# A change to a kernel

A Trainium2 kernel in raw Bass. Each change is traced through the code before it is run; then its result is given, and at the end why.

## The inputs

From the reference program:

~~~python
D_MODEL = 1024
BATCH = 1
SEQ = 256
DEPTH = 1
HEAD_DIM = 64
NSA_HEADS = 8
NSA_KV_GROUPS = 2
NSA_HPG = NSA_HEADS // NSA_KV_GROUPS
NSA_WIDTH = NSA_HEADS * HEAD_DIM
NSA_KV_WIDTH = NSA_KV_GROUPS * HEAD_DIM
CMP_LEN = 32
CMP_STRIDE = 16
CMP_HIDDEN = 2 * HEAD_DIM
SLC_BLOCK = 64
SLC_TOPN = 16
WINDOW = 512
MOBA_HEADS = 8
MOBA_WIDTH = MOBA_HEADS * HEAD_DIM
MOBA_BLOCK = 256
MOBA_TOPK = 3
TOTAL_HEADS = NSA_HEADS + MOBA_HEADS
Q_CHUNK = 32
RMS_EPS = 1e-6
COL_WIDTHS = (NSA_WIDTH, 6 * NSA_KV_WIDTH, 3 * NSA_HEADS, NSA_WIDTH, 3 * MOBA_WIDTH, MOBA_WIDTH, 2 * D_MODEL)
IN_COLS = NSA_WIDTH + 6 * NSA_KV_WIDTH + 3 * NSA_HEADS + NSA_WIDTH + 3 * MOBA_WIDTH + MOBA_WIDTH + 2 * D_MODEL
GRID_W = 64
CTX_LEN = 256
H_A = 8
KV_A = 2
G_A = H_A // KV_A
DH_A = 64
WINDOW_2 = 128
BLOCK = 128
BAND = BLOCK + 2 * WINDOW_2
H_B = 8
NOPE_B = 64
ROPE_B = 32
V_B = 64
Q_RANK = 384
KV_RANK = 256
MLA_SCALE = (NOPE_B + ROPE_B) ** -0.5
W_QA = H_A * DH_A
W_KA = KV_A * DH_A
def setup_inputs(seed=0):
    out = dict(first_inputs(seed))
    for name, value in second_inputs(seed + 1).items():
        if name != "x":
            out[name + "_2"] = value
    return out
def setup_inputs(seed=0):
    import zlib
    import numpy as np
    out = dict(_drawn_inputs(seed))
    spreads = {}
    factors = {'cmp_pe_k': 8.0,
     'ctx_2': 4.127,
     'b_mod_2': 8.0,
     'norm_attn_2': 8.0,
     'norm_ffn_2': 8.0,
     'sink_2': 8.0,
     'q_norm_2': 8.0,
     'kv_norm_2': 8.0,
     'w_q_up_2': 4.202}
    for name, (base, spread) in spreads.items():
        noise = np.random.default_rng([zlib.crc32(name.encode()), seed]).standard_normal(out[name].shape)
        drawn = base * np.exp(spread * noise) if base else spread * noise
        out[name] = __import__('jax').numpy.asarray(drawn.astype(out[name].dtype))
    for name, factor in factors.items():
        out[name] = (out[name] * factor).astype(out[name].dtype)
    return out
~~~

## The kernel

This version passes the check below. Parts that the changes do not touch are left out, as marked.

~~~python
from contextlib import ExitStack
import numpy as np
import concourse.bass as bass
from concourse import mybir
F32 = mybir.dt.float32
F32R = mybir.dt.float32r
ALU = mybir.AluOpType
ACT = mybir.ActivationFunctionType
AX_X = mybir.AxisListType.X
P = 128
S = 256
TOK = S // P
D = 1024
KC = D // P
HD = 64
EPS = 1e-6
FAR = 1e30
# ... lines 18 to 21 left out
CMPW = 16
# ... lines 23 to 28 left out
HB, NOPE, ROPE, QK = 8, 64, 32, 96
MLA_SCALE = float(QK) ** -0.5
# ... lines 31 to 34 left out
STREAM = (["W0", "W1", "W2", "W3", "W4", "M0", "WC", "W5", "M1", "W6", "M2", "W7", "M3", "W8", "M4", "W9", "M5",
# ... lines 36 to 41 left out
SECOND = STREAM.index("WA")
LATE = {"KU0": 0, "X2": 1, "X1": 0, "X0": 1, "QU": 0, "KU1": 1, "OUT0": 2, "OUT1": 3}
EXPERT_CYCLE = [0, 1, 4, 5, 6, 7, 2, 3, 8]
def buffer_of(n):
    if n >= N_DENSE:
        return EXPERT_CYCLE[(n - N_DENSE) % len(EXPERT_CYCLE)]
    return n % 2 if n < SECOND else LATE.get(STREAM[n], (1, 4, 0)[(n - SECOND) % 3])
BUFFER = [buffer_of(n) for n in range(len(STREAM))]
TURN = [BUFFER[:n + 1].count(BUFFER[n]) for n in range(len(STREAM))]
SPLIT = [n for n in STREAM if n in ("WA", "WB", "WO0", "WO1") or n != "W0" and n[0] in "WX" and n[1:].isdigit()]
WIDTH = {"W2": 280, "X2": 416}
DENSE = ["xT00", "xT01", "xT10", "xT11", "qa0", "qa1", "kvc", "kvs", "va0", "va1", "qb0", "qb1",
# ... lines 54 to 74 stand in the diff
            "X0": "xa10", "QU": "qu11", "KU1": "xkv11", "OUT0": "ou10", "OUT1": "ou11"}
NSA, WIN, MOBA = range(3)
# ... lines 77 to 82 stand in the diff
          "ckv01": [("high", 3), ("low", 3)]}
SQUARES = ["x0", "x1", "wo00", "cc0", "cc1", "wo10", "wo01", "x00", "x01", "wo11", "x10", "x11", "q0", "kv0", "q1", "kv1",
           "ou00", "ou01", "ou10", "ou11", "f00", "f01", "f10", "f11"]
def squared(name):
    return SQUARES.index(name) + 1
def schedule():
# ... lines 89 to 97 stand in the diff
        if name in MOD_AFTER:
            out.append(("mod", MOD_AFTER[name]))
        if name in ROUND_AFTER:
            r = ROUND_AFTER[name]
            if r < len(UNITS):
                out.append(("score", r))
            if 0 <= r - 1 < len(UNITS):
                out.append(("turn", r - 1))
            if 0 <= r - 2:
                out.append(("pv", r - 2))
        if name == "cO1":
            out.append(("ya", 0))
        if name == "gA11":
            out.append(("yb", 0))
        if name == "wa11":
            out.append(("context", 0))
# ... lines 114 to 117 left out
def build(nc, A, out):
    ctx = ExitStack()
    with ctx:
        def sem(name):
            return ctx.enter_context(nc.semaphore(name))
# ... lines 123 to 143 left out
        sp = sb("sp", 1536)
        pt = sb("pt", 1536)
        lat = sb("lat", 2176)
        ident = sb("ident", P)
        modr = sb("modr", 1536)
# ... lines 149 to 151 left out
        def view(tensor, start, cols, pattern=None, **sizes):
            v = tensor[:, start:start + cols]
            return v.rearrange(pattern, **sizes) if pattern else v
# ... lines 155 to 238 left out
        kwin = view(vv, 0, 512)
        rt = view(sp, 0, 1280, "p (i d) -> p i d", i=2)
# ... lines 241 to 243 left out
        qwT = view(pt, 0, 1024, "p (j s) -> p j s", j=4)
# ... lines 245 to 247 left out
        lcT = view(lat, 1280, 512, "p (c s) -> p c s", c=2)
        qmT = turned[:, :].rearrange("p (h s) -> p h s", h=HB)
# ... lines 250 to 256 stand in the diff
        pick = view(lat, 0, 512, "p (j q) -> p j q", j=4)
        nfin = gG
        xs = view(tz, 0, 2048, "p (g c s) -> p g c s", g=2, c=KC)
        oh = view(modr, 0, 1024, "p (t s) -> p t s", t=TOK)
        ohv = view(pt, 0, 1024, "p (t s) -> p t s", t=TOK)
        ohT = view(qk, 4096, 1024, "p (g s) -> p g s", g=NG)
        hE = view(sp, 0, 512)
        hA = view(sp, 512, 512)
        hT = view(sp, 1024, 512)
        yE = view(pt, 0, 1024)
# ... lines 267 to 273 left out
        sink = tiny(8)
# ... lines 275 to 289 left out
        mx2 = tiny(32)
        nm2 = tiny(32)
        sm2 = tiny(32)
        sk2 = tiny(32)
        rc2 = tiny(32)
# ... lines 295 to 298 left out
        affT = view(pt, 1024, 256)
        work = view(pt, 1280, 256)
        top8 = tiny(8)
        msk = view(sp, 0, 256)
        cum = view(sp, 256, 256)
        zer = view(sp, 512, 256)
        partial = view(sp, 768, 256, "p (t s) -> p t s", t=TOK)
        bank = [ctx.enter_context(nc.psum_tensor(f"bank{i}", [P, 512], F32)) for i in range(8)]
        DB = [bank[i] for i in (0, 1, 3, 4, 5, 6, 7, 2)]
        MB = bank[2]
        SB = bank[3:5]
        TB = bank[5:7]
# ... lines 311 to 316 stand in the diff
        e_used = sem("e_used")
        d_ready = [sem(f"d_ready{i}") for i in range(8)]
# ... lines 319 to 328 left out
        wmask_in = sem("wmask_in")
# ... lines 330 to 349 left out
        masked = sem("masked")
# ... lines 351 to 367 left out
        u_scores = sem("u_scores")
        u_masked = sem("u_masked")
        u_neg = sem("u_neg")
        u_exp = sem("u_exp")
        u_turn = sem("u_turn")
        u_turned_a = sem("u_turned_a")
        u_turned_v = sem("u_turned_v")
        u_pv = sem("u_pv")
        u_out = sem("u_out")
# ... lines 377 to 382 stand in the diff
        aff_ready = sem("aff_ready")
        slots_ready = sem("slots_ready")
# ... lines 385 to 405 left out
        def kept(eng, name):
            eng.wait_ge(d_free[BANK_OF[name]], USE_OF[name])
# ... lines 408 to 423 left out
        def released(eng, name):
            if name in SPLIT:
                eng.wait_ge(split_v, 4 * SPLIT.index(name) + 4)
# ... lines 427 to 430 left out
            else:
                group, part = name[1:].split(".")
                eng.wait_ge(e_used, 12 * int(group) + 4 * "GUD".index(name[0]) + int(part) + 1)
# ... lines 434 to 441 left out
        def mla_turned(name):
            i = 2 * int(name[2])
            return {"qm": qmT, "kx": kmT[:, :, S:2 * S], "kc": kmT[:, :, 0:S]}[name[:2]][0:QK, i:i + 2, :]
        def unit_of(u):
            if u < 16:
# ... lines 447 to 453 stand in the diff
                eng.wait_ge(u_turned_v, by_vector)
            else:
                eng.wait_ge(u_turned_a, u + 1 - by_vector)
        def unit_turned(eng, u, copy):
            eng.wait_ge(u_turn, u + 1)
            if u >= 8:
                eng.wait_ge(u_pv, u // 4 - 1)
            _, b, q = unit_of(u)
            return copy(pT[u // 4 % 2][:, b, :, q * P:(q + 1) * P],
                        TB[u % 2][:, :].rearrange("p (i q) -> p i q", i=4))
# ... lines 464 to 469 left out
        def _(eng):
# ... lines 471 to 473 left out
            for n, name in enumerate(STREAM):
# ... lines 475 to 481 left out
                elif b == 4:
                    eng.wait_ge(scores, len(UNITS))
                elif b in (2, 3):
                    filled(eng, LAST_USE[SPLIT[-1]])
                elif b == 5:
                    eng.wait_ge(u_scores, 32)
# ... lines 488 to 513 left out
        def _(eng):
# ... lines 515 to 522 left out
            def copy(dst, src, name=None, scale=1.0):
# ... lines 524 to 528 left out
            def sum_squares(src, k, junk):
                if n_sq[0]:
                    eng.wait_ge(squares, n_sq[0])
                act.activation(junk, src, ACT.Square, accum_out=ss[:, k:k + 1]).then_inc(squares, 1)
                n_sq[0] += 1
            for t in range(TOK):
                eng.wait_ge(x_in[t], 16)
                sum_squares(xn[:, t, :], t, pt[:, 0:D])
            def load_constants():
                for dst, name in constants:
                    eng.dma_start(dst, A[name]).then_inc(const_in, 16)
                eng.dma_start(sink, A["sink"].to_broadcast([P, 8])).then_inc(const_in, 16)
            def turned_mod(name, dst, add, mult):
                filled(eng, name)
                t = int(name[-2])
                for c in range(4):
                    k = 4 + c
# ... lines 546 to 551 stand in the diff
                    name = SPLIT[n]
                    if q == 0:
                        arrived(eng, name)
                    if n:
                        quarter_released(eng, n - 1, q)
                    copy(quarter(weight_parts, name, q), quarter(slot(name), name, q)).then_inc(split_a, 1)
                elif kind == "high":
                    arrived(eng, "X2")
                    quarter_released(eng, X2_SPLIT - 1, n)
                    copy(quarter(weight_parts, "X2", n), quarter(slot("X2"), "X2", n)).then_inc(split_a, 1)
                elif kind == "square":
                    for h in range(2):
                        eng.wait_ge(x1_ready, 2 * n + h + 1)
                        sum_squares(xn[:, n, 512 * h:512 * h + 512], 10 + n if h else 8 + n, sp[:, 0:512])
                elif kind == "score":
                    u = n
                    eng.wait_ge(maxed, u + 1)
                    for b in range(2):
                        for q in range(TOK):
                            k = spn[:, u % 2, b, P * q:P + S * q]
# ... lines 572 to 577 stand in the diff
                    if u >= 2:
                        eng.wait_ge(pvs, u - 1)
                    copy(ptn[:, u % 2, 0, :], TB[0][:, 0:CAUSAL]).then_inc(turned_a, 1)
                elif kind == "dense":
                    name = n
                    if name in ("xT00", "xT01"):
# ... lines 584 to 587 left out
                        for c in range(4 * h, 4 * h + 4):
                            ins = act.activation(u32[:, c, 0:P], D_(name)[:, (c - 4 * h) * P:(c - 4 * h + 1) * P], ACT.Copy,
                                                 scale=gcol[:, c:c + 1])
                        leave(ins, name)
                    elif name == "xT11":
                        for h in range(2):
                            kept(eng, f"xT0{h}")
                            kept(eng, f"xT1{h}")
                            copy(uhigh[:, 4 * h:4 * h + 4, :], u32[:, 4 * h:4 * h + 4, :]).then_inc(high_ready, 1)
# ... lines 597 to 605 left out
                    elif name in ("va0", "va1"):
# ... lines 607 to 610 left out
                        if t == 1:
                            eng.wait_ge(const_in, 16 * (len(constants) + 1))
                            act.activation(ccE, cc, ACT.Tanh, scale=0.5).then_inc(cond_tanh, 1)
# ... lines 614 to 633 left out
                    elif name == "cT":
                        kept(eng, name)
                        act.activation(cE, cH, ACT.Tanh, scale=0.5).then_inc(c_act, 1)
                    elif name == "cS":
                        eng.wait_ge(c_vec, 2)
                        act.activation(cS, cS, ACT.Exp).then_inc(c_act, 1)
# ... lines 640 to 654 left out
                    elif name in ("hT01", "hT11"):
# ... lines 656 to 658 left out
                        copy(uhigh[:, 4:8, t * P:(t + 1) * P], hfull[:, 4:8, t * P:(t + 1) * P]).then_inc(high_ready, 1)
# ... lines 660 to 672 left out
                    elif name[:2] in ("bG", "bF"):
# ... lines 674 to 676 left out
                        if name == "bF1":
                            kept(eng, "modT2")
                            eng.dma_start(modr[:, 0:1024], A["window_mask"]).then_inc(wmask_in, 16)
# ... lines 680 to 689 left out
                    elif name in ("qwT0", "qwT1"):
                        filled(eng, name)
                        t = int(name[3])
                        copy(qwT[:, :, t * P:(t + 1) * P], D_(name)[:, :].rearrange("p (j s) -> p j s", j=4), name,
                             HD ** -0.5)
                    elif name[:2] == "qu":
# ... lines 696 to 698 left out
                        copy(qcat[:, t, :, :].rearrange("p h d -> p (h d)")[:, 480 * h:480 * h + w], D_(name)[:, 0:w], name)
                    elif name[:3] in ("ckv", "xkv"):
# ... lines 701 to 703 left out
                        src = D_(name)[:, :].rearrange("p (h d) -> p h d", h=4)
                        copy(kcat[:, tk, 4 * h:4 * h + 4, 0:NOPE], src[:, :, 0:64])
                        leave(copy(vm[:, tk, 4 * h:4 * h + 4, :], src[:, :, 64:128]), name)
# ... lines 707 to 735 stand in the diff
                    ins = act.activation(xs[:, g % 2, c, :], src[:, c * P:(c + 1) * P], ACT.Identity,
                                         bias=mc[:, 0, 24 + c:25 + c], scale=scl[:, 2, c:c + 1])
                return ins
            def soft(t):
                eng.wait_ge(logit_max, t + 1)
                leave(act.activation(aff[:, t, :], D_(f"ls{t}")[:, 0:E], ACT.Exp, bias=rst[:, t:t + 1],
                                     accum_out=rst[:, 2 + t:3 + t]), f"ls{t}")
# ... lines 743 to 758 left out
            for g in range(NG):
# ... lines 760 to 762 left out
                act.activation(hE, bank[0][:, :], ACT.Tanh, scale=0.5).then_inc(e_tanh, 1)
                if g == 0:
                    eng.wait_ge(side_turn, 1)
                    copy(ohT[:, 0:2, :], bank[2][:, :].rearrange("p (g s) -> p g s", g=2)).then_inc(side_a, 1)
# ... lines 767 to 770 left out
                copy(hT, bank[0][:, :], scale=0.5).then_inc(e_hT, 1)
# ... lines 772 to 774 left out
                copy(yE[:, 0:512], bank[2][:, :]).then_inc(e_y, 1)
            for n, (h, t) in enumerate((h, t) for h in range(2) for t in range(TOK)):
                eng.wait_ge(f_in, n + 1)
                sum_squares(xn[:, t, 512 * h:512 * h + 512], 4 * h + t, sp[:, 0:512])
        @block.gpsimd
        def _(eng):
# ... lines 781 to 787 left out
            pool.memset(view(vc, 3520, 544), 0.0).then_inc(zeroed, 1)
            eng.wait_ge(zeroed, 1)
# ... lines 790 to 799 stand in the diff
                if n == 1:
                    eng.wait_ge(blocks_ready, 2)
                    pool.memset(view(vc, 512, 512), 0.0).then_inc(zeroed, 1)
                    both = [t_.rearrange("p (a b) -> p a b", a=4) for t_ in (tabs[:, 0:8 * CAUSAL], A["moba_table"])]
                    for i in range(2):
                        eng.wait_ge(masked, 6 + 2 * i)
                        eng.dma_start(both[0][:, i::2], both[1][:, i::2]).then_inc(moba_table_in[i], 16)
                if n == 3:
                    kept(eng, "wb11")
# ... lines 809 to 814 left out
        def _(eng):
            pe_ = nc.tensor
            def begin(name):
                if USE_OF[name] >= 2:
                    eng.wait_ge(d_free[BANK_OF[name]], USE_OF[name] - 1)
                return D_(name)
            def turn(dst, src, n=P, m=P):
                return pe_.transpose(dst, src, ident[0:n, 0:n])
# ... lines 823 to 873 left out
            def dense(name):
# ... lines 875 to 895 left out
                elif name[:2] in ("va", "vb", "za", "zb", "gA", "gB"):
                    t = int(name[2])
                    sl = {"va": "W2", "vb": "W5", "za": "W6", "zb": "W7", "gA": "W8", "gB": "W10"}[name[:2]]
                    if name[:2] in ("gA", "gB") and name[3] == "1":
                        sl = {"gA": "W9", "gB": "W11"}[name[:2]]
# ... lines 901 to 992 left out
                elif name[:3] in ("ckv", "xkv"):
                    t, h = int(name[3]), int(name[4])
                    sl = "KU0" if name[0] == "c" else "KU1"
# ... lines 996 to 1021 left out
                elif name[:2] == "xa":
# ... lines 1023 to 1026 left out
                    sl = f"X{h}"
# ... lines 1028 to 1072 left out
            def mod_slot(n):
# ... lines 1074 to 1079 left out
                for k in range(2):
                    for j in range(4):
                        c = n % 4 * 2 + k
                        ins = pe_.matmul(MB[32 * j:32 * j + 32, :], csil[:, c, :], w[:, k, 512 * j:512 * j + 512],
                                         start=(c == 0), stop=(c == KC - 1), tile_position=(0, 32 * j))
                ins.then_inc(mod_used, 1)
            def operands(u):
                kind, j = UNITS[u]
# ... lines 1088 to 1096 stand in the diff
                    q, k = operands(n)
                    if n == 0:
# ... lines 1099 to 1104 left out
                    if n:
                        eng.wait_ge(masked, n)
                    pe_.matmul(SB[0][:, :], q[:, P:S], k.rearrange("p g s -> p (g s)"), start=True, stop=True)
                    pe_.matmul(SB[1][:, 0:S].rearrange("p (g s) -> p g s", g=2), q[:, 0:P], k[:, :, 0:P],
# ... lines 1109 to 1119 left out
                elif kind == "pv":
# ... lines 1121 to 1133 left out
                    for b in range(2):
                        c = HD * b if typ != MOBA else HD * (2 * j + b)
                        o = VB[:, 128 * b:128 * b + 128]
                        pr = ptn[:, u % 2, b, :]
                        pe_.matmul(o[:, 0:64], pr[:, 0:P], v[:, 0, c:c + HD], start=True, stop=True)
# ... lines 1139 to 1163 stand in the diff
                        kept(eng, x)
# ... lines 1165 to 1174 stand in the diff
                    eng.wait_ge(turned_b, len(UNITS))
# ... lines 1176 to 1182 stand in the diff
                    turned_out(eng, 4 * p + 2)
                    turned_out(eng, 4 * p + 3)
                    if p >= 2:
                        eng.wait_ge(u_out, p - 1)
                    else:
                        eng.wait_ge(outs, len(UNITS))
                for i in tiles:
                    for b in range(2):
                        if p < 4:
                            v = (pc[:, i, P + HD * b:P + HD * (b + 1)] if i < 2 else
                                 xv[:, (i - 2) * P + HD * b:(i - 2) * P + HD * (b + 1)])
# ... lines 1194 to 1214 left out
            def tail(name):
# ... lines 1216 to 1248 left out
                elif name in ("gx0", "gx1"):
                    eng.wait_ge(oh_ready, 1)
                    begin(name)
                    done(gather(D_(name), 0, int(name[2])), name)
            def gather(o, g, half):
                for i in range(4):
                    c = 4 * half + i
                    for t in range(TOK):
                        ins = pe_.matmul(o[:, i * P:(i + 1) * P], rn[:, t, c * P:(c + 1) * P], oh[:, t, g * P:(g + 1) * P],
                                         start=(t == 0), stop=(t == TOK - 1))
                return ins
            def first_output(h, first, last):
# ... lines 1261 to 1274 stand in the diff
                    latent_scores(s)
                if s >= 3:
                    first_tile = 0 if s % 2 else 2
# ... lines 1278 to 1286 stand in the diff
            first_output(0, 6, KC)
            first_output(1, 6, KC)
            for name in TAIL:
                tail(name)
            for g in range(NG):
# ... lines 1292 to 1333 left out
                for i in range(4):
                    arrived(eng, f"D{g}.{i}")
                    w = [expert_weights(f"D{g}.{i}", e) for e in range(EG)]
                    for h in range(2):
                        if h == 1 and f"D{g}.{i}" == STREAM[-1]:
                            eng.wait_ge(last_in, 16)
                        for e in range(EG):
                            ins = pe_.matmul(bank[2 + h][32 * e:32 * e + 32, :], hT[:, i * P + 32 * e:i * P + 32 * e + 32],
                                             w[e][:, 512 * h:512 * h + 512], start=(i == 0), stop=(i == 3),
                                             tile_position=(0, 32 * e))
# ... lines 1344 to 1354 left out
        def _(eng):
# ... lines 1356 to 1362 left out
            def mean_root(k, w, width, n_squares):
                eng.wait_ge(squares, n_squares)
                dve.tensor_scalar(ss[:, k:k + w], ss[:, k:k + w], 1.0 / width, EPS, ALU.mult, ALU.add).then_inc(means, 1)
# ... lines 1366 to 1370 left out
            def half_root(k, k_first, n_squares):
                eng.wait_ge(squares, n_squares)
                dve.scalar_tensor_tensor(ss[:, k:k + 1], ss[:, k:k + 1], 1.0 / D, ss[:, k_first:k_first + 1],
                                         ALU.mult, ALU.add).then_inc(means, 1)
# ... lines 1375 to 1397 left out
            def half_mean(k, k_first, n_squares):
                eng.wait_ge(squares, n_squares)
                dve.scalar_tensor_tensor(ss[:, k:k + 1], ss[:, k:k + 1], 1.0 / D, ss[:, k_first:k_first + 1],
                                         ALU.mult, ALU.add).then_inc(means, 1)
# ... lines 1402 to 1416 left out
            def rope_queries(t):
                kept(eng, f"xa{t}0")
                rotate(px[:, t, 0:512].rearrange("p (h d) -> p h d", d=HD), t, 8, 16, 0).then_inc(roped, 1)
# ... lines 1420 to 1436 left out
            def rope_q(t):
                kept(eng, f"qu{t}0")
                kept(eng, f"qu{t}1")
                rotate(qcat[:, t, :, NOPE:QK], t, HB, 8, 256).then_inc(cat_ready, 1)
# ... lines 1441 to 1446 left out
            def unit_mask(u):
                kind, j = UNITS[u]
# ... lines 1449 to 1463 left out
                ins.then_inc(masked, 1)
                eng.wait_ge(masked, u + 1)
                dve.tensor_scalar(nm[:, u % 2, :], mx[:, u % 2, :], -1.0, None, ALU.mult).then_inc(maxed, 1)
            def unit_out(u):
                kind, j = UNITS[u]
# ... lines 1469 to 1475 left out
                for b in range(2):
                    h = j + 4 * b if kind != MOBA else 2 * j + b
                    for q in range(TOK):
                        o = VB[:, 128 * b + 64 * q:128 * b + 64 * q + 64]
                        r = rc[:, u, 2 * b + q:2 * b + q + 1]
                        dst = (ob if kind == MOBA else oa)[:, q, HD * h:HD * h + HD]
                        if kind == WIN:
                            ins = dve.scalar_tensor_tensor(dst, o, r, dst, ALU.mult, ALU.add)
# ... lines 1484 to 1487 left out
            def low_part(name, dst, high):
                n_high[0] += 1
# ... lines 1490 to 1495 stand in the diff
                    name = SPLIT[n]
# ... lines 1497 to 1502 stand in the diff
                                      quarter(weight_parts, "X2", n).bitcast(F32), ALU.subtract).then_inc(split_v, 1)
                elif kind == "residual":
                    eng.wait_ge(roots, n_mean[0])
                    for h in range(2):
                        kept(eng, f"wo{n}{h}")
                        x = xn[:, n, 512 * h:512 * h + 512]
                        dve.scalar_tensor_tensor(x, rn[:, n, 512 * h:512 * h + 512], rs[:, 14 + n:15 + n], x, ALU.mult, ALU.add)\
                           .then_inc(x1_ready, 1)
                elif kind == "mean":
                    first_half(8 + n, squared(f"x{n}0"))
                    half_mean(10 + n, 8 + n, squared(f"x{n}1"))
                elif kind == "norm":
                    eng.wait_ge(roots, n_mean[0])
                    eng.wait_ge(x1_ready, 2 * n + 2)
                    dve.tensor_scalar(rn[:, n, :], xn[:, n, :], rs[:, 10 + n:11 + n], None, ALU.mult).then_inc(normed, 1)
                elif kind == "score":
                    unit_mask(n)
                elif kind == "turn":
                    u = n
                    eng.wait_ge(turns, u + 1)
                    if u >= 2:
                        eng.wait_ge(pvs, u - 1)
                    dve.tensor_copy(ptn[:, u % 2, 1, :], TB[1][:, 0:CAUSAL]).then_inc(turned_b, 1)
                elif kind == "pv":
                    unit_out(n)
                elif kind == "mod":
                    if n % 4 == 3:
                        eng.wait_ge(mod_used, n + 1)
                        eng.wait_ge(bias_in[min(n // 4, 1)], 16)
                        dve.tensor_tensor(mod[:, n // 4, :], MB[:, :], bias[n // 4], ALU.add).then_inc(mod_kept, 1)
# ... lines 1533 to 1548 left out
                elif kind == "dense":
# ... lines 1550 to 1663 left out
                    elif name[:2] == "wb":
# ... lines 1665 to 1671 left out
                        dve.tensor_tensor(m, m, e, ALU.add).then_inc(m_ready, 1)
# ... lines 1673 to 1737 left out
                    elif name in ("qu01", "qu11"):
                        rope_q(int(name[2]))
                    elif name[:2] in ("qm", "kx", "kc") and int(name[2]) % 2 == 1:
# ... lines 1741 to 1788 stand in the diff
                    c = 4 + i
                    ins = dve.tensor_scalar(xs[:, g % 2, c, :], src[:, i * P:(i + 1) * P], scl[:, 2, c:c + 1],
                                            mc[:, 0, 24 + c:25 + c], ALU.mult, ALU.add)
# ... lines 1792 to 1795 left out
            def softened(t):
                name = f"ls{t}"
                filled(eng, name)
                dve.tensor_reduce(rst[:, t:t + 1], D_(name)[:, 0:E], AX_X, ALU.max, negate=True).then_inc(logit_max, 1)
# ... lines 1800 to 1805 left out
            for name in TAIL:
# ... lines 1807 to 1809 left out
                if name[:2] == "ou":
# ... lines 1811 to 1818 left out
                    dve.tensor_tensor(x, x, r, ALU.add).then_inc(x2_ready, 1)
# ... lines 1820 to 1877 left out
            for h in range(2):
# ... lines 1879 to 1883 left out
                for t in range(TOK):
                    dve.tensor_tensor(xn[:, t, cols], xn[:, t, cols], rn[:, t, cols], ALU.add).then_inc(f_in, 1)
# ... lines 1886 to 1892 left out
def shape_tables():
# ... lines 1894 to 1906 left out
    bias = np.full((P, 2, 4, 2, CMPW), -FAR, np.float32)
# ... lines 1908 to 1933 left out
def stream_of(a):
    w = a["w_in"][0]
    pair = np.concatenate([np.arange(64) + 64 * h for j in range(4) for h in (j, 4 + j)])
# ... lines 1937 to 2002 left out
~~~

## The check

Each version is built for the chip and then run in the instruction-level simulator with its race detector on. The run must end, and the outputs must be finite and agree with the reference within bounds. A version can fail by a data race, a semaphore race, a deadlock, NaN or inf, wrong values, a read of memory that it has not written, or a refusal by the build. The simulator fills memory that was never written with NaN and refuses most reads of bytes that still belong to an earlier tile.

## Change 1, to the kernel above

~~~diff
--- before.py
+++ after.py
@@ -54,21 +54,21 @@
          "kb0", "cH", "kb1", "cT", "vb0", "cK", "vb1", "cS", "za0", "za1", "cP", "zb0", "zb1",
          "cO0", "cO1", "gA00", "gA10", "yaT0", "gA01", "yaT1", "gA11", "modT0", "wa00", "ybT0",
          "wa10", "ybT1", "wa01", "wa11", "gB00", "gB10", "cxT00", "cxT01", "cxT10", "cxT11",
-         "gB01", "gB11", "wb00", "ck0", "wb10", "ck1", "wb01", "wb11", "mT00", "mT10", "mT01",
+         "gB01", "gB11", "wb00", "ck0", "wb10", "mT00", "ck1", "mT10", "wb01", "wb11", "mT01",
          "mT11", "modT1", "wo00", "cc0", "cc1", "wo10", "clT", "wo01", "wo11", "hT00", "hT01",
          "ckv00", "ckv01", "ckv10", "ckv11", "hT10", "hT11", "xa02", "kc0", "xa12", "modT2", "kc1",
          "xa01", "bG0", "bG1", "xa11", "kc2", "bF1", "kc3", "bF0", "xa00", "lq0",
          "xa10", "lq1", "lk0", "lk1", "qu00", "qu01", "xkv00", "xkv01", "qwT0", "qu10", "qwT1", "kwT",
          "qu11", "xkv10", "xkv11", "qm0", "qm1", "qm2", "qm3", "kx0", "kx1", "kx2", "kx3"]
 TAIL = ["ou00", "ou01", "ou10", "rT00", "rT01", "ou11", "rT10", "rT11", "lg1", "ls1", "afT", "slT", "gx0", "gx1"]
-ROUTER = {"xT10": 2, "xT11": 3, "ou00": 2, "ou01": 3, "rT00": 2, "rT01": 3, "rT10": 4, "rT11": 5, "lg0": 6, "ls0": 7, "lg1": 6, "ls1": 7}
+ROUTER = {"hT00": 2, "hT01": 3, "hT10": 4, "hT11": 5, "xT10": 2, "xT11": 3, "rT00": 2, "rT01": 3, "rT10": 4, "rT11": 5, "lg0": 6, "ls0": 7, "lg1": 6, "ls1": 7}
 GROUPS = [name for name in DENSE + TAIL if name not in ROUTER]
 BANK_OF = {name: n % 2 for n, name in enumerate(GROUPS)} | ROUTER
 assert BANK_OF["gx0"] == 0 and BANK_OF["gx1"] == 1
 ORDER = DENSE + ["lg0", "ls0"] + TAIL
 USE_OF = {name: sum(BANK_OF[m] == BANK_OF[name] for m in ORDER[:n + 1]) for n, name in enumerate(ORDER)}
 MOD_AFTER = {"qb1": 0, "cT": 1, "za0": 2, "za1": 3, "cO1": 4, "gA11": 5, "wa10": 6, "wa11": 7,
-             "gB10": 8, "gB11": 9, "ck1": 10, "wb11": 11}
+             "gB10": 8, "gB11": 9, "ck1": 10, "clT": 11}
 LAST_USE = {"W0": "qa1", "W1": "kvs", "W2": "va1", "W3": "qb1", "W4": "kb1", "W5": "vb1", "W6": "za1", "W7": "zb1",
             "W8": "gA10", "W9": "gA11", "W10": "gB10", "W11": "gB11", "WA": "wa11", "WB": "wb11", "WC": "cH",
             "C0": "ck1", "C1": "cc1", "KU0": "ckv11", "WO0": "wo10", "WO1": "wo11", "X2": "xa12", "X1": "xa11",
@@ -77,6 +77,7 @@
 UNITS = [(NSA, j) for j in range(4)] + [(WIN, j) for j in range(4)] + [(MOBA, j) for j in range(4)]
 ROUND_AFTER = {name: r for r, name in enumerate(
     ["qb0", "qb1", "kb0", "kb1", "vb0", "vb1", "za0", "za1", "zb0", "zb1", "gA00", "gA10", "gA01", "gA11"])}
+SPLIT_AT = {"WO0": {"wb01": (2, 0), "wb11": (1, 1)}, "WO1": {"wo10": (3, 1)}}
 X2_SPLIT = SPLIT.index("X2")
 ACROSS = {"wo01": [("high", 0), ("residual", 0), ("square", 0), ("high", 1), ("mean", 0), ("low", 0), ("norm", 0)],
           "wo11": [("high", 2), ("low", 1), ("residual", 1)], "ckv00": [("square", 1), ("mean", 1), ("low", 2), ("norm", 1)],
@@ -89,9 +90,16 @@
     out = []
     for name in DENSE:
         for k in range(1, len(SPLIT)):
-            if LAST_USE[SPLIT[k - 1]] == name and SPLIT[k] != "X2":
+            if LAST_USE[SPLIT[k - 1]] == name and SPLIT[k] not in SPLIT_AT and SPLIT[k] != "X2":
                 out += [("split", (k, q)) for q in range(4)]
+        def quarters(when):
+            for sl, at in SPLIT_AT.items():
+                for _ in range(at.get(name, (0, 0))[when]):
+                    k = SPLIT.index(sl)
+                    out.append(("split", (k, sum(i == ("split", (k, q)) for i in out for q in range(4)))))
+        quarters(0)
         out.append(("dense", name))
+        quarters(1)
         if name == "xT11":
             out += [("split", (0, q)) for q in range(4)]
         out += ACROSS.get(name, [])
@@ -250,7 +258,7 @@
         kmT = tabs[:, :].rearrange("p (h s) -> p h s", h=HB)
         wB = view(modr, 0, 1024, "p (t k) -> p t k", t=TOK)
         oT = zz[:, :].rearrange("p (c s) -> p c s", c=KC)
-        weights2 = [view(sp, 0, 512), view(sp, 512, 512), view(sp, 1024, 512), view(modr, 1024, 512)]
+        soft_at = [view(modr, 1024, 512), view(pt, 1024, 512), view(sp, 0, 512), view(sp, 512, 512)]
         pT = [view(where, 0, 2048, "p (b i q) -> p b i q", b=2, i=4) for where in (mo, rows)]
         mod = modr[:, :].rearrange("p (r n) -> p r n", r=3)
         bias = [view(tabs, 3072, 512), view(vc, 3072, 512), view(vc, 3584, 512)]
@@ -311,6 +319,9 @@
         VB = bank[7]
         OB = (VB, MB)
         S4 = (bank[3], bank[4], bank[0], bank[1])
+        def score_bank(u):
+            s = u // 2
+            return S4[(2 * (s - 1) if s else 0) % 4 + u % 2]
         slot_in = [sem(f"slot_in{i}") for i in range(BUFFERS)]
         last_in = sem("last_in")
         mod_used = sem("mod_used")
@@ -377,6 +388,7 @@
         u_sink = sem("u_sink")
         u_summed = sem("u_summed")
         u_recip = sem("u_recip")
+        u_norm_even = sem("u_norm_even")
         u_norm = sem("u_norm")
         x2_ready = sem("x2_ready")
         logit_max = sem("logit_max")
@@ -447,7 +459,7 @@
                 return u // 4, u % 2, u // 2 % 2
             return (u - 16) // 4, u // 2 % 2, u % 2
         def vector_turns(u):
-            return u % 2 == 1
+            return u % 4 == 3 if u < 16 else u % 2 == 1
         def turned_out(eng, u):
             by_vector = sum(vector_turns(i) for i in range(u + 1))
             if vector_turns(u):
@@ -546,6 +558,18 @@
                     ins = act.activation(dst[:, k, t * P:(t + 1) * P], D_(name)[:, c * P:(c + 1) * P], ACT.Identity,
                                          bias=add[:, k:k + 1], scale=mult[:, k:k + 1])
                 leave(ins, name)
+            def soften(u):
+                eng.wait_ge(u_neg, u + 1)
+                if u < 16:
+                    act.activation(soft_at[u % 4], soft_at[u % 4], ACT.Exp, bias=nm2[:, u:u + 1],
+                                   accum_out=sm2[:, u:u + 1]).then_inc(u_exp, 1)
+                    j, b, _ = unit_of(u)
+                    h = 4 * b + j
+                    act.activation(sk2[:, u:u + 1], sink[:, h:h + 1], ACT.Exp, bias=nm2[:, u:u + 1]).then_inc(u_sink, 1)
+                else:
+                    eng.wait_ge(u_turn, u - 3)
+                    act.activation(soft_at[u % 4], score_bank(u)[:, :], ACT.Exp, bias=nm2[:, u:u + 1], scale=MLA_SCALE,
+                                   accum_out=sm2[:, u:u + 1]).then_inc(u_exp, 1)
             for kind, n in SCHEDULE:
                 if kind == "split":
                     n, q = n
@@ -572,6 +596,9 @@
                             ins = act.activation(k, k, ACT.Exp, bias=nm[:, u % 2, 2 * b + q:2 * b + q + 1],
                                                  accum_out=sums[:, u, 2 * b + q:2 * b + q + 1])
                     ins.then_inc(exps, 1)
+                elif kind == "pair":
+                    soften(2 * n)
+                    soften(2 * n + 1)
                 elif kind == "turn":
                     u = n
                     eng.wait_ge(turns, u + 1)
@@ -707,29 +734,21 @@
                     elif name[:2] in ("qm", "kx", "kc") and int(name[2]) % 2 == 0:
                         filled(eng, name)
                         copy(mla_turned(name), D_(name)[0:QK, :].rearrange("p (h s) -> p h s", h=2), name)
-            def soften(u):
-                eng.wait_ge(u_neg, u + 1)
-                if u < 16:
-                    act.activation(weights2[u % 4], weights2[u % 4], ACT.Exp, bias=nm2[:, u:u + 1],
-                                   accum_out=sm2[:, u:u + 1]).then_inc(u_exp, 1)
-                    j, b, _ = unit_of(u)
-                    h = 4 * b + j
-                    act.activation(sk2[:, u:u + 1], sink[:, h:h + 1], ACT.Exp, bias=nm2[:, u:u + 1]).then_inc(u_sink, 1)
-                else:
-                    eng.wait_ge(u_turn, u - 3)
-                    act.activation(weights2[u % 4], S4[u % 4][:, :], ACT.Exp, bias=nm2[:, u:u + 1], scale=MLA_SCALE,
-                                   accum_out=sm2[:, u:u + 1]).then_inc(u_exp, 1)
             def finished(p):
                 eng.wait_ge(u_pv, p + 1)
                 copy(oT[:, p, :], OB[p % 2][:, 0:S]).then_inc(u_out, 1)
-            for s in range(17):
+            for s in range(2, 17):
+                if s == 2:
+                    for u in range(2):
+                        unit_turned(eng, u, copy).then_inc(u_turned_a, 1)
                 if s < 16:
                     soften(2 * s)
                     soften(2 * s + 1)
                 if s >= 4 and s % 2 == 0:
                     finished((s - 4) // 2)
-                if s >= 1:
-                    unit_turned(eng, 2 * s - 2, copy).then_inc(u_turned_a, 1)
+                for u in (2 * s - 2, 2 * s - 1):
+                    if not vector_turns(u):
+                        unit_turned(eng, u, copy).then_inc(u_turned_a, 1)
             finished(7)
             def chosen(src, g):
                 for c in range(4):
@@ -790,10 +809,10 @@
             for n, (k, w) in enumerate([(0, 1), (1, 1), (2, 2), (6, 2), (14, 1), (10, 1), (15, 1), (11, 1), (10, 2), (12, 2),
                                         (14, 1), (15, 1), (4, 1), (5, 1)]):
                 if n == 10:
-                    for u in range(32):
+                    for u in range(0, 32, 2):
                         eng.wait_ge(u_recip, u + 1)
-                        pool.tensor_scalar(weights2[u % 4], weights2[u % 4], rc2[:, u:u + 1], None, ALU.mult)\
-                            .then_inc(u_norm, 1)
+                        pool.tensor_scalar(soft_at[u % 4], soft_at[u % 4], rc2[:, u:u + 1], None, ALU.mult)\
+                            .then_inc(u_norm_even, 1)
                 eng.wait_ge(means, n + 1)
                 pool.tensor_tensor(rs[:, k:k + w], ss[:, k:k + w], half[:, 2:3].to_broadcast([P, w]), ALU.pow)\
                     .then_inc(roots, 1)
@@ -1088,9 +1107,32 @@
                 q = qbT if kind == MOBA else qaT
                 k = {NSA: ksD, WIN: kwD, MOBA: kbD[:, j, :, :]}[kind]
                 return q[:, j, :], k
+            def scores_free(s):
+                if s == 1:
+                    eng.wait_ge(u_masked, 2)
+                if s == 2:
+                    for x in ("kx2", "kx3"):
+                        kept(eng, x)
+                if s >= 3:
+                    eng.wait_ge(u_masked, 2 * s - 2)
+                if s >= 10:
+                    eng.wait_ge(u_exp, 2 * s - 2)
+            def window_scores(s):
+                if s == 0:
+                    for x in ("qwT0", "qwT1", "kwT"):
+                        kept(eng, x)
+                    eng.wait_ge(masked, len(UNITS))
+                scores_free(s)
+                for b in range(2):
+                    j, _, q = unit_of(2 * s)
+                    h = slice(HD * b, HD * b + HD)
+                    pe_.matmul(score_bank(2 * s + b)[:, :], qwT[h, j, q * P:(q + 1) * P], kwin[h, :], start=True, stop=True,
+                               tile_position=(HD * b, 0)).then_inc(u_scores, 1)
             for kind, n in SCHEDULE:
                 if kind == "dense":
                     dense(n)
+                elif kind == "pair":
+                    window_scores(n)
                 elif kind == "mod":
                     mod_slot(n)
                 elif kind == "score":
@@ -1139,25 +1181,6 @@
                         pe_.matmul(o[:, 64:128], pr[:, P:2 * P], v[:, 0, c:c + HD], start=True, stop=False)
                         ins = pe_.matmul(o[:, 64:128], pr[:, 2 * P:3 * P], v[:, 1, c:c + HD], start=False, stop=True)
                     ins.then_inc(pvs, 1)
-            def scores_free(s):
-                if s >= 2:
-                    eng.wait_ge(u_masked, 2 * s - 2)
-                if s >= 10:
-                    eng.wait_ge(u_exp, 2 * s - 2)
-            def window_scores(s):
-                if s == 0:
-                    for x in ("qwT0", "qwT1", "kwT"):
-                        kept(eng, x)
-                    eng.wait_ge(masked, len(UNITS))
-                if s == 1:
-                    for x in ("kx2", "kx3"):
-                        kept(eng, x)
-                scores_free(s)
-                for b in range(2):
-                    j, _, q = unit_of(2 * s)
-                    h = slice(HD * b, HD * b + HD)
-                    pe_.matmul(S4[(2 * s + b) % 4][:, :], qwT[h, j, q * P:(q + 1) * P], kwin[h, :], start=True, stop=True,
-                               tile_position=(HD * b, 0)).then_inc(u_scores, 1)
             def latent_scores(s):
                 if s == 8:
                     for x in ("qm2", "qm3"):
@@ -1165,10 +1188,10 @@
                 scores_free(s)
                 for u in (2 * s, 2 * s + 1):
                     h, q = (u - 16) // 2, u % 2
-                    pe_.matmul(S4[u % 4][:, :], qmT[0:QK, h, q * P:(q + 1) * P], kmT[0:QK, h, :], start=True, stop=True)\
+                    pe_.matmul(score_bank(u)[:, :], qmT[0:QK, h, q * P:(q + 1) * P], kmT[0:QK, h, :], start=True, stop=True)\
                        .then_inc(u_scores, 1)
             def unit_turn(u):
-                eng.wait_ge(u_norm, u + 1)
+                eng.wait_ge((u_norm_even, u_norm)[u % 2], u // 2 + 1)
                 if u == 0:
                     eng.wait_ge(turned_a, len(UNITS))
                 if u == 1:
@@ -1176,7 +1199,7 @@
                 if u >= 2:
                     turned_out(eng, u - 2)
                 for i in range(4):
-                    ins = turn(TB[u % 2][:, i * P:(i + 1) * P], weights2[u % 4][:, i * P:(i + 1) * P])
+                    ins = turn(TB[u % 2][:, i * P:(i + 1) * P], soft_at[u % 4][:, i * P:(i + 1) * P])
                 ins.then_inc(u_turn, 1)
             def pair_pv(p, tiles):
                 if 0 in tiles:
@@ -1261,14 +1284,18 @@
                 name = f"ou0{h}"
                 if first == 0:
                     arrived(eng, f"OUT{h}")
-                    eng.wait_ge(u_exp, 29 + h)
+                    eng.wait_ge(u_exp, 30)
+                    begin(name)
                 w = weights(f"OUT{h}", KC, 512)
                 for c in range(first, last):
                     eng.wait_ge(u_out, c + 1)
                     ins = pe_.matmul(D_(name)[:, :], oT[:, c, 0:P], w[:, c, :], start=(c == 0), stop=(c == KC - 1))
                 if last == KC:
                     done(ins, name)
-            for s in range(17):
+            for s in range(2, 17):
+                if s == 2:
+                    unit_turn(0)
+                    unit_turn(1)
                 if s < 8:
                     window_scores(s)
                 elif s < 16:
@@ -1278,9 +1305,8 @@
                     pair_pv((s - 3) // 2, range(first_tile, first_tile + 2))
                 if s == 16:
                     first_output(0, 0, 4)
-                if s >= 1:
-                    unit_turn(2 * s - 2)
-                    unit_turn(2 * s - 1)
+                unit_turn(2 * s - 2)
+                unit_turn(2 * s - 1)
             first_output(0, 4, 6)
             pair_pv(7, range(4))
             first_output(1, 0, 6)
@@ -1490,6 +1516,41 @@
                 eng.wait_ge(high_ready, n_high[0])
                 leave(dve.scalar_tensor_tensor(dst, D_(name)[:, :].rearrange("p (c s) -> p c s", c=4), 0.5, high.bitcast(F32),
                                                ALU.mult, ALU.subtract), name)
+            def unit_max(u):
+                _, _, q = unit_of(u)
+                eng.wait_ge(u_scores, u + 1)
+                if u == 0:
+                    eng.wait_ge(wmask_in, 16)
+                if u < 16:
+                    if u >= 4:
+                        eng.wait_ge(u_turn, u - 3)
+                    ins = dve.tensor_tensor_reduce(soft_at[u % 4], score_bank(u)[:, :], wB[:, q, :], 1.0, -3e38, ALU.add,
+                                                   ALU.max, mx2[:, u:u + 1])
+                else:
+                    ins = dve.tensor_reduce(mx2[:, u:u + 1], score_bank(u)[:, :], AX_X, ALU.max)
+                ins.then_inc(u_masked, 1)
+            def unit_neg(u):
+                eng.wait_ge(u_masked, u + 1)
+                if u < 16:
+                    j, b, _ = unit_of(u)
+                    h = 4 * b + j
+                    ins = dve.tensor_scalar(nm2[:, u:u + 1], mx2[:, u:u + 1], sink[:, h:h + 1], -1.0, ALU.max, ALU.mult)
+                else:
+                    ins = dve.tensor_scalar(nm2[:, u:u + 1], mx2[:, u:u + 1], -MLA_SCALE, None, ALU.mult)
+                ins.then_inc(u_neg, 1)
+            def unit_sum(u):
+                eng.wait_ge(u_exp, u + 1)
+                if u < 16:
+                    eng.wait_ge(u_sink, u + 1)
+                    dve.tensor_tensor(sm2[:, u:u + 1], sm2[:, u:u + 1], sk2[:, u:u + 1], ALU.add).then_inc(u_summed, 1)
+            def unit_recip(u):
+                unit_sum(u)
+                if u < 16:
+                    eng.wait_ge(u_summed, u + 1)
+                dve.reciprocal(rc2[:, u:u + 1], sm2[:, u:u + 1]).then_inc(u_recip, 1)
+                if u % 2:
+                    eng.wait_ge(u_recip, u + 1)
+                    dve.tensor_scalar(soft_at[u % 4], soft_at[u % 4], rc2[:, u:u + 1], None, ALU.mult).then_inc(u_norm, 1)
             for kind, n in SCHEDULE:
                 if kind == "split":
                     n, q = n
@@ -1497,6 +1558,13 @@
                     eng.wait_ge(split_a, 4 * n + q + 1)
                     dve.tensor_tensor(quarter(weight_parts[:, SLOT:], name, q), quarter(slot(name), name, q),
                                       quarter(weight_parts, name, q).bitcast(F32), ALU.subtract).then_inc(split_v, 1)
+                elif kind == "pair":
+                    for u in (2 * n, 2 * n + 1):
+                        unit_max(u)
+                        unit_neg(u)
+                elif kind == "weigh":
+                    unit_recip(2 * n)
+                    unit_recip(2 * n + 1)
                 elif kind == "low":
                     eng.wait_ge(split_a, 4 * X2_SPLIT + n + 1)
                     dve.tensor_tensor(quarter(weight_parts[:, SLOT:], "X2", n), quarter(slot("X2"), "X2", n),
@@ -1741,48 +1809,15 @@
                         filled(eng, name)
                         leave(dve.tensor_copy(mla_turned(name), D_(name)[0:QK, :].rearrange("p (h s) -> p h s", h=2)),
                               name)
-            def unit_max(u):
-                _, _, q = unit_of(u)
-                eng.wait_ge(u_scores, u + 1)
-                if u == 0:
-                    eng.wait_ge(wmask_in, 16)
-                if u < 16:
-                    if u >= 4:
-                        eng.wait_ge(u_turn, u - 3)
-                    ins = dve.tensor_tensor_reduce(weights2[u % 4], S4[u % 4][:, :], wB[:, q, :], 1.0, -3e38, ALU.add,
-                                                   ALU.max, mx2[:, u:u + 1])
-                else:
-                    ins = dve.tensor_reduce(mx2[:, u:u + 1], S4[u % 4][:, :], AX_X, ALU.max)
-                ins.then_inc(u_masked, 1)
-            def unit_neg(u):
-                eng.wait_ge(u_masked, u + 1)
-                if u < 16:
-                    j, b, _ = unit_of(u)
-                    h = 4 * b + j
-                    ins = dve.tensor_scalar(nm2[:, u:u + 1], mx2[:, u:u + 1], sink[:, h:h + 1], -1.0, ALU.max, ALU.mult)
-                else:
-                    ins = dve.tensor_scalar(nm2[:, u:u + 1], mx2[:, u:u + 1], -MLA_SCALE, None, ALU.mult)
-                ins.then_inc(u_neg, 1)
-            def unit_sum(u):
-                eng.wait_ge(u_exp, u + 1)
-                if u < 16:
-                    eng.wait_ge(u_sink, u + 1)
-                    dve.tensor_tensor(sm2[:, u:u + 1], sm2[:, u:u + 1], sk2[:, u:u + 1], ALU.add).then_inc(u_summed, 1)
-            def unit_recip(u):
-                if u < 16:
-                    eng.wait_ge(u_summed, u + 1)
-                dve.reciprocal(rc2[:, u:u + 1], sm2[:, u:u + 1]).then_inc(u_recip, 1)
-            for s in range(17):
+            for s in range(2, 17):
                 if s < 16:
                     for u in (2 * s, 2 * s + 1):
                         unit_max(u)
                         unit_neg(u)
-                    unit_sum(2 * s)
                     unit_recip(2 * s)
-                if s >= 1:
+                if vector_turns(2 * s - 1):
                     unit_turned(eng, 2 * s - 1, dve.tensor_copy).then_inc(u_turned_v, 1)
                 if s < 16:
-                    unit_sum(2 * s + 1)
                     unit_recip(2 * s + 1)
             def chosen(src, g):
                 for i in range(4):
~~~

### Trace

1. Hunks in order.
   - DENSE moves mT00, ck1, mT10. ROUTER takes hT00..hT11 into banks indexed 2..5 and lets ou00/ou01 go. MOD_AFTER moves mod 11 from wb11 to clT.
   - SPLIT_AT is added, and `schedule()` gets `quarters`, which places the WO0/WO1 split quarters.
   - `weights2` becomes `soft_at`: modr 1024, pt 1024, sp 0, sp 512.
   - `score_bank` and the semaphore `u_norm_even` are added. `vector_turns` changes below 16.
   - ACT: `soften` moves up, a "pair" branch is added, and the final loop starts at s=2.
   - Pool normalises even units only.
   - PE: `scores_free`/`window_scores` move up, a "pair" branch is added, `unit_turn` waits on two semaphores, `first_output` gets `begin`, and the loop starts at s=2 with turns of units 0 and 1.
   - DVE: the unit functions move up, "pair" and "weigh" branches are added, odd units are normalised here, and the loop starts at s=2.

2. DENSE and ROUTER. Does `assert BANK_OF["gx0"] == 0` still hold? The names of DENSE+TAIL that ROUTER excluded were xT10, xT11, ou00, ou01, four rT, lg1 and ls1, ten in all. Now they are four hT, xT10, xT11, four rT, lg1 and ls1, twelve. GROUPS shrinks by two, so the parity of its last two names, gx0 and gx1, is unchanged. The assert holds.

3. The hT banks. Index 2 of `DB` is bank[3], index 3 bank[4], index 4 bank[5], index 5 bank[6]: the SB and TB banks of the twelve units. Could hT00 overwrite live scores? The last unit's "pv" goes out after round 13 (gA11), far ahead of hT00 in DENSE. The unit chain runs masked, maxed, exps, turn, turned_a/turned_b, pv. `kept(eng, ...)` and `begin` cover the earlier dense user: hT00 has USE_OF 2 and so waits for xT10's release. Nothing printed shows a fault there, though part of the waiting in "pv" is left out.

4. SPLIT_AT. At wb01 `quarters(0)` appends WO0 quarters 0 and 1. At wb11 it appends quarter 2 before the dense entry and quarter 3 after. The count over `out` yields 0, 1, 2, 3. For WO1, `"wo10": (3, 1)` yields 0..2 and then 3. Each slot gets four quarters, in the order that `split_a` value 4n+q+1 expects. The bodies of `quarter_released` and `arrived` are left out, so the safety of the earlier quarters is not decided here.

5. `soft_at` memory. pt 1024..1535 lies beyond `qwT` (pt 0..1023). modr 1024..1535 lies beyond `wB` (modr 0..1023). `affT` and `work` share pt 1024 but belong to the tail. No overlap among the four slots appears in the printed views.

6. `score_bank`. s=0 gives S4[0,1], s=1 gives S4[0,1], s=2 gives S4[2,3], s=3 gives S4[0,1]. So s=1 reuses the banks of s=0, and `scores_free(1)` waits `u_masked >= 2`, which closes that reuse. For s=2 (banks 0 and 1) it waits for kx2 and kx3. For s=3 it waits `u_masked >= 4`, which covers s=1. These fit a design in which s=0 and s=1 run early, inside the dense schedule.

7. Where do s=0 and s=1 now run? All three final loops read `range(2, 17)`. The removed trips are PE `window_scores(0)` and `(1)`, ACT `soften(0..3)`, and DVE `unit_max`/`unit_neg`/`unit_recip` for 0..3. Their replacements are the branches `elif kind == "pair"` on the three engines and `elif kind == "weigh"` on DVE. Does SCHEDULE contain these kinds?

8. The emitters in `schedule()`: the split line, `quarters` ("split"), ("dense", name), the xT11 split line, `out += ACROSS.get(name, [])`, then mod, score, turn, pv, ya, yb and context. ACROSS is printed whole across the diff context and the line ending `"ckv01": [("high", 3), ("low", 3)]}`: its kinds are high, low, residual, square, mean and norm. No line of the diff adds ("pair", n) or ("weigh", n).

9. Four lines after the "context" append are left out. Could they emit "pair"? The diff leaves them as they were. Before the change the helpers were defined after the SCHEDULE loops and the final loops ran s=0 and s=1 themselves, so nothing then called for such entries. On the printed lines the branches are dead code.

10. Running the tails with that, PE first. At s=2 it calls `unit_turn(0)`, which begins with `eng.wait_ge((u_norm_even, u_norm)[u % 2], u // 2 + 1)`, so it waits `u_norm_even >= 1`. The only increment is Pool's, in `for u in range(0, 32, 2)`.

11. Pool at n == 10, u=0: `eng.wait_ge(u_recip, u + 1)`, needing `u_recip >= 1`. `u_recip` is incremented only in DVE's `unit_recip`.

12. DVE at s=2, u=4: `unit_max(4)` waits `u_scores >= 5`. `u_scores` is incremented only by the `window_scores` and `latent_scores` matmuls on PE, which stand behind `unit_turn(0)` in PE's in-order stream. The value is 0. Had scores 2 run first it would reach only 2, still short of 5.

13. ACT at s=2: `unit_turned(eng, 0, copy)` waits `u_turn >= 1`, which PE's `unit_turn(0)` would give. The ring is PE on Pool, Pool on DVE, DVE on PE, with ACT on PE. No engine can move, whatever the timing.

14. Remaining places. `u_norm` now counts odd units on DVE, and `u // 2 + 1` matches one increment per odd unit. DVE's `tensor_scalar` and Pool's `tensor_scalar` work on SBUF slots, so both are legal. `turned_out` sums `vector_turns` and agrees with the ACT and DVE loops. In `first_output`, `begin` replaces the wait of 29+h, which is consistent with ou00/ou01 joining GROUPS.

15. Weighing. The moves inside the dense part show no certain fault on printed lines. The missing "pair" and "weigh" entries stop every engine at the start of the second attention on every schedule. The forecast is a deadlock, reached before any output is written.

Verdict before the run: it deadlocks (chance of passing: 4 in 100).

### Result

The version deadlocked.

~~~text
DeadlockException: Deadlock detected!
simulate(): machine quiescent with 30 timeline(s) still parked — deadlock:
  core 0 I-1077: parked on SemWait { wait: SyncWait { sync_type: semaphore, id: 190, ant_name: Some("u_recip"), wait_mode: sem_ge_imm, wait_value: Some(1), wait_reg: None }, receive_overhead_ns: 35 }
  core 0 I-168: parked on SemWait { wait: SyncWait { sync_type: semaphore, id: 179, ant_name: Some("u_scores"), wait_mode: sem_ge_imm, wait_value: Some(32), wait_reg: None }, receive_overhead_ns: 0 }
  core 0 I-3078: parked on SemWait { wait: SyncWait { sync_type: semaphore, id: 191, ant_name: Some("u_norm_even"), wait_mode: sem_ge_imm, wait_value: Some(1), wait_reg: None }, receive_overhead_ns: 12 }
[cut]
~~~

## Trying a fix

Steps 7 to 13 found it: `u_norm_even` and `u_recip` both wait for 1, as in steps 10 and 11, and `u_scores` is waited on for 32. `schedule()` must emit "pair" and "weigh" for pairs 0 and 1, late enough that `rt` is spent.

~~~diff
--- before.py
+++ after.py
@@ -79,4 +79,5 @@
     ["qb0", "qb1", "kb0", "kb1", "vb0", "vb1", "za0", "za1", "zb0", "zb1", "gA00", "gA10", "gA01", "gA11"])}
 SPLIT_AT = {"WO0": {"wb01": (2, 0), "wb11": (1, 1)}, "WO1": {"wo10": (3, 1)}}
+PAIR_AT = {"qm3": [("pair", 0)], "kx0": [("weigh", 0)], "kx1": [("pair", 1)], "kx3": [("weigh", 1)]}
 X2_SPLIT = SPLIT.index("X2")
 ACROSS = {"wo01": [("high", 0), ("residual", 0), ("square", 0), ("high", 1), ("mean", 0), ("low", 0), ("norm", 0)],
@@ -120,4 +121,5 @@
         if name == "wa11":
             out.append(("context", 0))
+        out += PAIR_AT.get(name, [])
     return out
 SCHEDULE = schedule()
~~~

Both pairs are scored, softened and given reciprocals before the final loops, so `unit_turn(0)` is fed and `unit_max(4)` finds `u_scores` at 5 once scores 2 run. Each new entry waits only on entries before it. Pair 1 writes `sp` after the rotations. The risk is a left-out view of `pt` or `sp` still live during the `kx` names, or a race the deadlock hid; passing is likelier. Chance of passing: 77 in 100.

The patched version passed the check.

The run confirms that the ring is gone; the patched version was not run on a chip. The patch cures the fault. That `rt` is spent by `qm3` is a guess at left-out lines. "Each new entry waits only on entries before it" is false: in a "pair", `soften` waits for `u_neg` of the same entry.

## Why change 1 failed

A wait can be met only if the increment it counts is issued by an instruction that does not itself stand behind that wait. The rule comes from the code: each engine takes its stream in order. Before the change the tail loops started at s=0, so the trip that scored units 0 and 1 came ahead of the first `unit_turn`. A chip would hang too, since the semaphores are never raised (not run).

The trace in hindsight. The forecast was right, and by the real cause. Steps 7 and 8 decided it, by listing what `schedule()` appends; steps 10 to 13 give the ring.

Step 14 is false in "`begin` replaces the wait of 29+h": the wait stays as `eng.wait_ge(u_exp, 30)` for both halves, and `begin(name)` is added after it.

Step 9 rested on four left-out lines; the deadlock and the passing run settle that they emit neither kind for pairs 0 and 1. Step 4 left `quarter_released` and `arrived` open; the patched version keeps those placements and passes, which closes that in the simulator. Step 5 compared the four slots without testing `rt`, a view of sp 0 to 1279, which overlaps the slots of units 2 and 3. The patched version writes those slots only from the entry after `kx1`, and the simulator pass covers that placement; the chip is not settled.

To carry over. When a change shortens a loop and moves its first trips into branches of a schedule, check that the schedule actually emits those kinds, then follow the first wait on each semaphore that the moved trips used to raise.
